# A change to a kernel

A Trainium2 kernel in Tile. Each change is traced through the code before it is run; then its result is given, and at the end why.

## The reference

~~~python
import math
import jax, jax.numpy as jnp
from jax import lax
import numpy as np
D_MODEL = 1024
BATCH = 1
SEQ = 2048
DEPTH = 1
DEC_BATCH = 1
DEC_SEQ = 32
PAST_LEN = 1024
CHUNK = 64
N_HEADS = 8
N_KV = 2
HEAD_DIM = 128
ATT_W = N_HEADS * HEAD_DIM
KV_W = N_KV * HEAD_DIM
ROT_FRAC = 4
ROPE_THETA = 500000.0
IDX_HEADS = 8
IDX_DIM = 64
TOPK_MAX = 256
CONV_W = 3
CONV_DIM = D_MODEL
Q_BLOCK = 128
EPS = 1e-6
SPLIT_SIZES = (ATT_W, KV_W, KV_W, ATT_W, IDX_HEADS * IDX_DIM, IDX_DIM, IDX_HEADS,
               CONV_DIM, CONV_DIM, CONV_DIM, CONV_DIM, D_MODEL, D_MODEL)
PROJ_W = 4 * ATT_W // 2 + 2 * KV_W + IDX_HEADS * IDX_DIM + IDX_DIM + IDX_HEADS + 4 * CONV_DIM + 2 * D_MODEL
kernel_name = "hybrid_streaming_dsa_shortconv_step"
def rms_norm(x, g):
    xf = x.astype(jnp.float32)
    y = xf * lax.rsqrt(jnp.mean(xf * xf, axis=-1, keepdims=True) + EPS)
    return (y * g.astype(jnp.float32)).astype(x.dtype)
def partial_rope(x, pos):
    dh = x.shape[-1]
    rot = dh // ROT_FRAC
    half = rot // 2
    inv = ROPE_THETA ** (-2.0 * jnp.arange(half, dtype=jnp.float32) / rot)
    ang = pos.astype(jnp.float32)[:, None] * inv[None, :]
    cos = jnp.cos(ang)[:, None, :]
    sin = jnp.sin(ang)[:, None, :]
    xr = x[..., :rot].astype(jnp.float32)
    x1, x2 = xr[..., :half], xr[..., half:]
    out = jnp.concatenate([x1 * cos - x2 * sin, x2 * cos + x1 * sin], axis=-1)
    return jnp.concatenate([out.astype(x.dtype), x[..., rot:]], axis=-1)
def sparse_attention(q, qi, wi, q_pos, k, v, ki, k_pos, topk):
    B, Q = q.shape[0], q.shape[1]
    logits = jnp.einsum('bqhd,bsd->bqhs', qi, ki).astype(jnp.float32) * (IDX_DIM ** -0.5)
    score = jnp.einsum('bqh,bqhs->bqs', wi.astype(jnp.float32) * (IDX_HEADS ** -0.5),
                       jax.nn.relu(logits))
    admissible = (k_pos[None, :] // CHUNK) <= (q_pos[:, None] // CHUNK)
    score = jnp.where(admissible[None], score, -jnp.inf)
    _, idx = lax.top_k(score, topk)
    valid = admissible[jnp.arange(Q)[None, :, None], idx]
    bidx = jnp.arange(B)[:, None, None]
    kg = k[bidx, idx]
    vg = v[bidx, idx]
    qg = q.reshape(B, Q, N_KV, N_HEADS // N_KV, HEAD_DIM)
    s = jnp.einsum('bqhgd,bqkhd->bqhgk', qg, kg).astype(jnp.float32) * (HEAD_DIM ** -0.5)
    s = jnp.where(valid[:, :, None, None, :], s, -jnp.inf)
    p = jax.nn.softmax(s, axis=-1).astype(v.dtype)
    o = jnp.einsum('bqhgk,bqkhd->bqhgd', p, vg)
    return o.reshape(B, Q, ATT_W)
def encoder_layer(x, c, pos, past_k, past_v, past_ki, conv_state,
                  w_ada, b_ada, norm_g, w_in, q_norm_g, k_norm_g, conv_w, w_pa, w_pb, w_out):
    B, T, _ = x.shape
    P = past_k.shape[1]
    mod = jax.nn.silu(c) @ w_ada + b_ada
    shift, scale, gate = jnp.split(mod, 3, axis=-1)
    h = rms_norm(x, norm_g) * (1.0 + scale[:, None, :]) + shift[:, None, :]
    proj = h @ w_in
    (q, k, v, za, qi, ki, wi, u, bg, cg, zb, ga, gb) = jnp.split(
        proj, list(np.cumsum(SPLIT_SIZES)[:-1]), axis=-1)
    q = partial_rope(rms_norm(q.reshape(B, T, N_HEADS, HEAD_DIM), q_norm_g), pos)
    k = partial_rope(rms_norm(k.reshape(B, T, N_KV, HEAD_DIM), k_norm_g), pos)
    v = v.reshape(B, T, N_KV, HEAD_DIM)
    qi = partial_rope(qi.reshape(B, T, IDX_HEADS, IDX_DIM), pos)
    ki = partial_rope(ki[:, :, None, :], pos)[:, :, 0, :]
    k_all = jnp.concatenate([past_k, k], axis=1)
    v_all = jnp.concatenate([past_v, v], axis=1)
    ki_all = jnp.concatenate([past_ki, ki], axis=1)
    L = P + T
    k_pos = jnp.arange(L, dtype=jnp.int32)
    topk = min(TOPK_MAX, L // 4)
    qb = min(Q_BLOCK, T)
    nb = T // qb
    def to_blocks(a):
        return jnp.moveaxis(a.reshape((B, nb, qb) + a.shape[2:]), 1, 0)
    o = lax.map(lambda args: sparse_attention(args[0], args[1], args[2], args[3],
                                              k_all, v_all, ki_all, k_pos, topk),
                (to_blocks(q), to_blocks(qi), to_blocks(wi), pos.reshape(nb, qb)))
    o = jnp.moveaxis(o, 0, 1).reshape(B, T, ATT_W)
    a_out = (o * jax.nn.silu(za)) @ w_pa
    cv = cg * u
    cp = jnp.concatenate([conv_state, cv], axis=1)
    y_conv = conv_w[0] * cp[:, 0:T]
    for j in range(1, CONV_W):
        y_conv = y_conv + conv_w[j] * cp[:, j:j + T]
    b_out = (bg * y_conv * jax.nn.silu(zb)) @ w_pb
    new_conv = cp[:, -(CONV_W - 1):]
    merged = jax.nn.sigmoid(ga) * a_out + jax.nn.sigmoid(gb) * b_out
    y = x + gate[:, None, :] * (merged @ w_out)
    return y, k, v, ki, new_conv
def setup_inputs(seed: int = 0) -> dict:
    key = jax.random.key(seed)
    ks = jax.random.split(key, 20)
    f = jnp.float32
    nrm = lambda k, shape, s: jax.random.normal(k, shape, f) * s
    return {
        "x_prompt": nrm(ks[0], (BATCH, SEQ, D_MODEL), 1.0),
        "x_sample": nrm(ks[1], (DEC_BATCH, DEC_SEQ, D_MODEL), 1.0),
        "cache_k": nrm(ks[2], (DEC_BATCH, PAST_LEN, N_KV, HEAD_DIM), 1.0),
        "cache_v": nrm(ks[3], (DEC_BATCH, PAST_LEN, N_KV, HEAD_DIM), 1.0),
        "cache_idx_k": nrm(ks[4], (DEC_BATCH, PAST_LEN, IDX_DIM), 1.0),
        "state_conv": nrm(ks[5], (DEC_BATCH, CONV_W - 1, CONV_DIM), 1.0),
        "c_prompt": nrm(ks[6], (BATCH, D_MODEL), 1.0),
        "c_sample": nrm(ks[7], (DEC_BATCH, D_MODEL), 1.0),
        "w_ada": nrm(ks[8], (D_MODEL, 3 * D_MODEL), 0.5 * D_MODEL ** -0.5),
        "b_ada": nrm(ks[9], (3 * D_MODEL,), 0.01),
        "norm_g": 1.0 + nrm(ks[10], (D_MODEL,), 0.02),
        "w_in": nrm(ks[11], (D_MODEL, PROJ_W), D_MODEL ** -0.5),
        "q_norm_g": 1.0 + nrm(ks[12], (HEAD_DIM,), 0.02),
        "k_norm_g": 1.0 + nrm(ks[13], (HEAD_DIM,), 0.02),
        "conv_w": nrm(ks[14], (CONV_W, CONV_DIM), CONV_W ** -0.5),
        "w_pa": nrm(ks[15], (ATT_W, D_MODEL), ATT_W ** -0.5),
        "w_pb": nrm(ks[16], (CONV_DIM, D_MODEL), CONV_DIM ** -0.5),
        "w_out": nrm(ks[17], (D_MODEL, D_MODEL), D_MODEL ** -0.5),
    }
def reference(x_prompt, x_sample, cache_k, cache_v, cache_idx_k, state_conv, c_prompt, c_sample,
              w_ada, b_ada, norm_g, w_in, q_norm_g, k_norm_g, conv_w, w_pa, w_pb, w_out):
    dt = x_prompt.dtype
    yp = x_prompt
    for _ in range(DEPTH):
        yp, k_p, v_p, ki_p, conv_p = encoder_layer(
            yp, c_prompt, jnp.arange(SEQ, dtype=jnp.int32),
            jnp.zeros((BATCH, 0, N_KV, HEAD_DIM), dt), jnp.zeros((BATCH, 0, N_KV, HEAD_DIM), dt),
            jnp.zeros((BATCH, 0, IDX_DIM), dt), jnp.zeros((BATCH, CONV_W - 1, CONV_DIM), dt),
            w_ada, b_ada, norm_g, w_in, q_norm_g, k_norm_g, conv_w, w_pa, w_pb, w_out)
    ys = x_sample
    for _ in range(DEPTH):
        ys, k_s, v_s, ki_s, conv_s = encoder_layer(
            ys, c_sample, PAST_LEN + jnp.arange(DEC_SEQ, dtype=jnp.int32),
            cache_k, cache_v, cache_idx_k, state_conv,
            w_ada, b_ada, norm_g, w_in, q_norm_g, k_norm_g, conv_w, w_pa, w_pb, w_out)
    return (yp, ys, k_p, v_p, ki_p, conv_p, k_s, v_s, ki_s, conv_s)
_drawn_inputs = setup_inputs
def setup_inputs(seed=0):
    import zlib
    import numpy as np
    out = dict(_drawn_inputs(seed))
    spreads = {}
    factors = {'cache_k': 7.457,
     'cache_v': 5.783,
     'cache_idx_k': 6.604,
     'state_conv': 2.8,
     'b_ada': 2.865,
     'q_norm_g': 8.0,
     'k_norm_g': 2.766}
    for name, (base, spread) in spreads.items():
        noise = np.random.default_rng([zlib.crc32(name.encode()), seed]).standard_normal(out[name].shape)
        drawn = base * np.exp(spread * noise) if base else spread * noise
        out[name] = __import__('jax').numpy.asarray(drawn.astype(out[name].dtype))
    for name, factor in factors.items():
        out[name] = (out[name] * factor).astype(out[name].dtype)
    return out
~~~

## The kernel

This version passes the check below. Parts that the changes do not touch are left out, as marked.

~~~python
import math
from contextlib import ExitStack
import numpy as np
import concourse.bass as bass
import concourse.tile as tile
from concourse import mybir
from concourse._compat import with_exitstack
F32 = mybir.dt.float32
F32R = mybir.dt.float32r
BF16 = mybir.dt.bfloat16
I32 = mybir.dt.int32
AF = mybir.ActivationFunctionType
ALU = mybir.AluOpType
AX = mybir.AxisListType
PSUM = bass.MemoryType.PSUM
DRAM = bass.MemoryType.DRAM
P = 128
D = 1024
KT = 8
SEQ = 2048
NS = 32
PAST = 1024
LS = PAST + NS
NTOK = SEQ + NS
NB = 16
EPS = 1e-6
SCALE = 128 ** -0.5
NEG = -1e30
INADM = -3.0e38
TAKEN = -3.3e38
HUGE = 3.0e38
# ... lines 32 to 37 stand in the diff
    def __init__(self, **kw):
        self.__dict__.update(kw)
def cuts(n, unit=P, most=4):
    k = n // unit
    parts = []
    m = -(-k // most)
    for i in range(m):
        parts.append((k // m + (1 if i < k % m else 0)) * unit)
    out, o = [], 0
    for w in parts:
        out.append((o, w))
        o += w
    return out
# ... lines 51 to 65 left out
def body(ctx, tc, x_prompt, x_sample, cache_k, cache_v, cache_idx_k, state_conv, c_prompt, c_sample,
# ... lines 67 to 69 left out
    V, S, G, T = nc.vector, nc.scalar, nc.gpsimd, nc.tensor
    load = nc.sync.dma_start
    store = nc.sync.dma_start
    uid = [0]
    def nm(s):
        uid[0] += 1
        return f"{s}_{uid[0]}"
    cp = ctx.enter_context(tc.tile_pool(name="cp", bufs=1))
    dp = ctx.enter_context(tc.tile_pool(name="dp", bufs=1, space=DRAM))
    q_d = dp.tile([NTOK, 1024], F32, name="q_d", tag="q_d")
    k_d = dp.tile([NTOK, 256], F32, name="k_d", tag="k_d")
    v_d = dp.tile([NTOK, 256], F32, name="v_d", tag="v_d")
# ... lines 82 to 84 left out
    z_d = dp.tile([KT, P, NTOK], F32, name="z_d", tag="z_d")
    a_d = dp.tile([KT, P, NTOK], F32, name="a_d", tag="a_d")
# ... lines 87 to 89 left out
    m_d = [dp.tile([P, P * (b + 1)], BF16, name=f"m_d{b}", tag=f"m_d{b}") for b in range(NB)]
    ms_d = dp.tile([NS, LS], BF16, name="ms_d", tag="ms_d")
    ident = cp.tile([P, P], F32, name="ident")
# ... lines 93 to 100 left out
    ones = cp.tile([P, P], F32, name="ones")
# ... lines 102 to 110 left out
    amod = cp.tile([P, KT, 2], F32, name="amod")
    bmod = cp.tile([P, KT, 2], F32, name="bmod")
# ... lines 113 to 122 left out
    def x_rows(t):
        return x_prompt[0, t * P:(t + 1) * P] if t < NB else x_sample[0]
    def rsqrt_mean(dst, ss, n, width, tmp):
        G.tensor_scalar(tmp, ss, 1.0 / n, EPS, ALU.mult, ALU.add)
        G.tensor_tensor(dst, tmp, half[:tmp.shape[0], :width], ALU.pow)
    def split(hi, lo, src, eng=None):
        S.copy(hi, src)
        (eng or V).tensor_tensor(lo, src, hi.bitcast(F32), ALU.subtract)
# ... lines 131 to 135 left out
        pt = env.pst.tile([P, 512], F32, name=nm("pt"), tag="pt")
# ... lines 137 to 141 left out
    def index_steps(env, b, full):
        smp = b == NB
        n = NS if smp else P
        L = LS if smp else P * (b + 1)
        keys = env.kiS if smp else env.kiT
        parts = [(0, 352), (352, 352), (704, 352)] if smp else cuts(L)
        ip, pst, psi, small = env.ip, env.pst, env.psi, env.small
        st = {}
        steps = []
        def prep(g):
            qd = ip.tile([P, 4, 2, 64], F32, name=nm("qd"), tag="qd", bufs=2)
            src = qi_d[b * P:b * P + n, 256 * g:256 * g + 256].rearrange("t (h d) -> t h d", h=4)
            load(qd[:n, :, 0, :], src)
            load(qd[:n, :, 1, :], src)
            qh = st["qh"] = ip.tile([P, 4, P], F32R, name=nm("qh"), tag="qh", bufs=2)
            ql = st["ql"] = ip.tile([P, 4, P], F32R, name=nm("ql"), tag="ql", bufs=2)
            pt = pst.tile([P, 4, P], F32, name=nm("pt"), tag="pt")
            for h in range(4):
                T.transpose(pt[:, h, :n], qd[:n, h].rearrange("p a d -> p (a d)"), ident[:n, :n])
            split(qh[:, :, :n], ql[:, :, :n], pt[:, :, :n])
            if g == 0:
                st["sc"] = ip.tile([P, SEQ], F32, name=nm("sc"), tag="sc", bufs=2)
        def score(h, o, w):
            qh, ql, sc = st["qh"], st["ql"], st["sc"]
            pi = psi.tile([P, 512], F32, name=nm("pi"), tag="pi")
# ... lines 167 to 179 left out
        def close():
            if not smp:
                V.memset(st["sc"][0:64, L - 64:L], INADM)
# ... lines 183 to 188 left out
            mb = ip.tile([P, SEQ], F32, name=nm("low"), tag="low").bitcast(BF16)
            V.tensor_scalar(mb[:n, :L], st["sc"][:n, :L], TAKEN, NEG, ALU.is_gt, ALU.mult)
# ... lines 191 to 198 left out
        p_ = 257.0 / l0
# ... lines 200 to 204 left out
            ga = st["low"] = ip.tile([P, SEQ], F32, name=nm("low"), tag="low")
# ... lines 206 to 219 left out
            V.tensor_scalar(st["low"][:n, :L], st["sc"][:n, :L], t, None, ALU.is_ge, ALU.add, accum_out=dst)
# ... lines 221 to 230 left out
        def pick():
            w, sc, low = st["w"], st["sc"], st["low"]
# ... lines 233 to 266 left out
            V.tensor_scalar(low[:n, :L], low[:n, :L], kk, None, ALU.is_le)
            V.scalar_tensor_tensor(low[:n, :L], sc[:n, :L], v, low[:n, :L], ALU.is_equal, ALU.mult)
            V.scalar_tensor_tensor(low[:n, :L], sc[:n, :L], v, low[:n, :L], ALU.is_gt, ALU.add)
            mb = sc[:, :SEQ].bitcast(BF16)
            V.tensor_scalar(mb[:n, :L], low[:n, :L], 1.0, -NEG, ALU.subtract, ALU.mult)
            store(ms_d if smp else m_d[b], mb[:n, :L])
        def late(f):
            with tc.high_priority(-LATE):
                f()
        steps.append((0.1, lambda: late(bracket)))
        for i in range(ROUNDS):
# ... lines 278 to 283 stand in the diff
        hp = p1.enter_context(tc.tile_pool(name="hp", bufs=1))
        wp = p1.enter_context(tc.tile_pool(name="wp", bufs=2))
        fp = p1.enter_context(tc.tile_pool(name="fp", bufs=1))
# ... lines 287 to 299 stand in the diff
            row = small()
            V.tensor_copy(row[:2, :256], pa[:2, :256])
            for f in range(2):
                o = (i * 2 + f) * 2
                T.transpose(pm[:, o:o + 2], row[:2, f * P:(f + 1) * P], ident[:2, :2])
        def ada_bias(pm, f0, f1):
            V.tensor_tensor(mod[:, f0:f1, :], pm[:, 2 * f0:2 * f1].rearrange("p (f v) -> p f v", v=2),
                            vecs[:, f0:f1].unsqueeze(2).to_broadcast([P, f1 - f0, 2]), ALU.add)
        def start():
            pt = pst.tile([P, 512], F32, name=nm("pt"), tag="pt")
            T.transpose(pt[:, :88], raw, ident[:88, :88])
            V.tensor_copy(vecs, pt[:, :88])
            ct = small()[:, :16]
            S.activation(ct, vecs[:, 56:72], AF.Tanh, scale=0.5)
# ... lines 314 to 321 stand in the diff
            V.memset(tail, 0.0)
            V.tensor_copy(tail[:, :, 2:4].rearrange("p k j -> p j k"), vecs[:, 72:88].rearrange("p (j k) -> p j k", j=2))
# ... lines 324 to 330 stand in the diff
            pt = pst.tile([P, 512], F32, name=nm("pt"), tag="pt")
            T.transpose(pt[:16, :P], gt, ident)
            gs = small()
            V.tensor_copy(gs[:16, :P], pt[:16, :P])
            store(gate_d.rearrange("v (f p) -> (v f) p", p=P), gs[:16, :P])
        def tables():
            load(rowc, rows_in.rearrange("(o d) -> o d", o=1).broadcast_to([P, 32]))
            load(ropet[:, 0:NB, :], rope[0:SEQ, :].rearrange("(t p) c -> p t c", p=P))
            load(ropet[:NS, 16, :], rope[SEQ:, :])
            load(gq, q_norm_g.rearrange("(o d) -> o d", o=1).broadcast_to([P, P]))
# ... lines 341 to 372 stand in the diff
        for ct in range(KT):
            for nme, c0 in (("za", CZA), ("ga", CGA), ("gb", CGB), ("cg", CCG), ("u", CU), ("bg", CBG), ("zb", CZB)):
                FEAT.append((nme, ct, c0 + ct * P))
        wseq = ([c for _, c in TOK] + [[(c0, P)] for _, _, c0 in FEAT]) * 2
        wraw, wspl = {}, {}
        def w_load(i):
            if i in wraw or i >= len(wseq):
                return
            r, o = [], 0
            for (c0, w) in wseq[i]:
                for a in range(0, w, P):
                    b_ = min(P, w - a)
                    rt = wp.tile([P, KT, P], F32, name=nm("wr"), tag="wr", bufs=3)
                    load(rt[:, :, :b_], w_in[:, c0 + a:c0 + a + b_].rearrange("(kt p) c -> p kt c", p=P))
                    r.append((rt, o, b_))
                    o += b_
            wraw[i] = r
# ... lines 390 to 414 left out
        def norm_stage1(pm, n):
            sq = small()
# ... lines 417 to 436 left out
                    pm = psm.tile([P, 512], F32, name=nm("pm"), tag="pm")
# ... lines 438 to 487 left out
        def feat_steps(hb, w0):
# ... lines 489 to 493 left out
            def emit(i, j):
# ... lines 495 to 497 left out
                pm = psm.tile([P, 512], F32, name=nm("pm"), tag="pm")
# ... lines 499 to 508 left out
                        cv = st["cv"] = fp.tile([P, 1060], F32, name=nm("cv"), tag="cv")
# ... lines 510 to 514 left out
                elif nme == "u":
                    cv = st["cv"]
# ... lines 517 to 534 left out
                elif nme == "zb":
                    y = st["y"]
                    th = small()
# ... lines 538 to 542 left out
                else:
                    if j == 0:
                        st["gt", i] = fp.tile([P, 1056], F32, name=nm("gt"), tag="gt", bufs=2)
# ... lines 546 to 549 left out
                    if last:
                        dst = {"za": z_d, "ga": ga_d, "gb": gb_d}[nme]
                        store(dst[ct, :, tb:tb + ntk], g[:, :ntk])
            nf = len(FEAT)
            todo = [(i, j) for i in range(nf - 2) for j in range(len(chunks))]
            todo += [(i, j) for j in range(len(chunks)) for i in (nf - 2, nf - 1)]
            for i, j in todo:
                steps.append((1.0, lambda i=i, j=j: emit(i, j)))
            return steps
        def early_masks():
            for b in range(2):
                mb = ip.tile([P, SEQ], F32, name=nm("low"), tag="low").bitcast(BF16)
# ... lines 562 to 580 stand in the diff
                side.append((4, gate_rows))
                side.append((1, early_masks))
            else:
                ck = ip.tile([P, 8, 64], F32, name="ck", tag="qd", bufs=2)
# ... lines 585 to 592 stand in the diff
        cl = small()
# ... lines 594 to 606 stand in the diff
            vlo = kp.tile([P, NB, 256], F32R, name="vlo")
            def kv_tile(ksrc, vsrc, j, n):
                kt_ = ap_.tile([P, 512], F32, name=nm("kv"), tag="kv")
                load(kt_[:n, 0:256], ksrc)
                load(kt_[:n, 256:512], vsrc)
                split(vhi[:n, j, :], vlo[:n, j, :], kt_[:n, 256:512])
                pt = pst.tile([P, 512], F32, name=nm("pt"), tag="pt")
                for g in range(2):
# ... lines 615 to 654 stand in the diff
                            for k, (o, w) in enumerate(grp):
                                T.matmul(ps[:, k, :w], st["qh"][:, col:col + P], khi[:, g, o:o + w], start=True, stop=False)
                                T.matmul(ps[:, k, :w], st["qh"][:, col:col + P], klo[:, g, o:o + w], start=False, stop=False)
                                T.matmul(ps[:, k, :w], st["ql"][:, col:col + P], khi[:, g, o:o + w], start=False, stop=True)
                            o, w = grp[0]
                            if len(grp) == 2 and grp[1][1] == w:
                                ops = [(ps[:, :, :w], o, 2, w)]
# ... lines 662 to 704 stand in the diff
                    dg = ap_.tile([P, 2, 256], F32R, name=nm("dg"), tag="dg")
                    for k in range(2):
                        G.tensor_tensor(dg[:, k, :].rearrange("p (i q) -> p i q", i=2), ident.unsqueeze(1).to_broadcast([P, 2, P]),
# ... lines 708 to 746 stand in the diff
            gp = p3.enter_context(tc.tile_pool(name="gp", bufs=1))
            ep = p3.enter_context(tc.tile_pool(name="ep", bufs=2))
            psm = p3.enter_context(tc.tile_pool(name="psm3", bufs=6, space=PSUM))
            gate = gp.tile([P, 2, D], F32, name="gate")
            for v in range(2):
                load(gate[:, v, :], gate_d[v:v + 1, :].broadcast_to([P, D]))
            def w_get(src, c0, w):
                rt = wp.tile([P, KT, 256], F32, name=nm("wr"), tag="wr")
                load(rt[:, :, :w], src[:, c0:c0 + w].rearrange("(kt p) c -> p kt c", p=P))
                hi = wp.tile([P, KT, 256], F32R, name=nm("wh"), tag="wh")
                lo = wp.tile([P, KT, 256], F32R, name=nm("wl"), tag="wl")
# ... lines 758 to 760 left out
            for (t0, gn) in groups:
# ... lines 762 to 773 left out
                for c in range(KT):
# ... lines 775 to 779 left out
                    for nme, w_ in (("a", w_pa), ("b", w_pb)):
# ... lines 781 to 783 left out
                        for (o, w) in halves:
                            ps = psm.tile([P, 512], F32, name=nm("ps"), tag="ps")
# ... lines 786 to 792 left out
                tl = [(i * P, P) for i in range(4)] + ([(512, NS)] if gn > 512 else [])
                for cc in range(4):
                    whi, wlo = w_get(w_out, cc * 256, 256)
                    for (o, n) in tl:
                        smp = o == 512
                        xsrc = x_sample[0] if smp else x_prompt[0, t0 + o:t0 + o + n]
                        ydst = y_s[0] if smp else y_p[0, t0 + o:t0 + o + n]
                        xt = ep.tile([P, 256], F32, name=nm("x"), tag="x", bufs=4)
                        load(xt[:n], xsrc[:, cc * 256:(cc + 1) * 256])
                        ps = psm.tile([P, 512], F32, name=nm("ps"), tag="ps")
                        for kt in range(KT):
                            T.matmul(ps[:n, :256], mh[:, kt, o:o + n], whi[:, kt, :], start=(kt == 0), stop=False)
                            T.matmul(ps[:n, :256], mh[:, kt, o:o + n], wlo[:, kt, :], start=False, stop=False)
                            T.matmul(ps[:n, :256], ml[:, kt, o:o + n], whi[:, kt, :], start=False, stop=(kt == KT - 1))
                        yt = ep.tile([P, 256], F32, name=nm("yt"), tag="yt", bufs=4)
                        V.tensor_tensor(yt[:n], ps[:n, :256], gate[:n, 1 if smp else 0, cc * 256:(cc + 1) * 256], ALU.mult)
                        V.tensor_tensor(yt[:n], yt[:n], xt[:n], ALU.add)
                        store(ydst[:, cc * 256:(cc + 1) * 256], yt[:n])
    def general():
        with ExitStack() as pg:
            ip = pg.enter_context(tc.tile_pool(name="gip", bufs=1))
            psi = pg.enter_context(tc.tile_pool(name="gpsi", bufs=2, space=PSUM))
# ... lines 815 to 821 stand in the diff
                kt_ = ip.tile([P, 64], F32, name=nm("gk"), tag="gk", bufs=2)
                if t <= NB:
                    load(kt_[:n], ki_d[t * P:t * P + n, :])
                    idx_key(env, kiT if t < NB else kiS, t * P if t < NB else PAST, kt_[:n], n)
                else:
                    j = t - NB - 1
                    load(kt_, cache_idx_k[0, j * P:(j + 1) * P, :])
                    idx_key(env, kiS, j * P, kt_, P)
# ... lines 830 to 838 stand in the diff
    with tc.tile_pool(name="flp", bufs=1, space=PSUM) as flp:
        pf = flp.tile([P, 512], F32, name="pf")
        T.matmul(pf[:1, 0:1], flag, ones[:, 0:1], start=True, stop=True)
        V.tensor_copy(fi, pf[:1, 0:1])
    rv = nc.values_load(fi[0:1, 0:1], min_val=0, max_val=20 * P)
    with tc.If(rv > 0):
        general()
_INS = ["x_prompt", "x_sample", "cache_k", "cache_v", "cache_idx_k", "state_conv", "c_prompt", "c_sample",
        "w_ada", "b_ada", "norm_g", "w_in", "q_norm_g", "k_norm_g", "conv_w", "w_pa", "w_pb", "w_out"]
_OUTS = [(1, SEQ, D), (1, NS, D), (1, SEQ, 2, P), (1, SEQ, 2, P), (1, SEQ, 64), (1, 2, D),
         (1, NS, 2, P), (1, NS, 2, P), (1, NS, 64), (1, 2, D)]
def _consts():
# ... lines 851 to 858 left out
    rows = np.zeros(32, np.float32)
# ... lines 860 to 862 left out
def kernel(**inputs):
# ... lines 864 to 869 left out
    for name, a in src.items():
        a = np.ascontiguousarray(a)
        arrays[f"in_{name}_dram"] = a
        args.append(nc.dram_tensor(f"in_{name}_dram", a.shape, mybir.dt.from_np(a.dtype), kind="ExternalInput").ap())
    for i, shape in enumerate(_OUTS):
        args.append(nc.dram_tensor(f"out_{i}_dram", shape, F32, kind="ExternalOutput").ap())
# ... lines 876 to 879 left out
~~~

## The check

Each version is built for the chip and then run in the instruction-level simulator with its race detector on. The run must end, and the outputs must be finite and agree with the reference within bounds. A version can fail by a data race, a semaphore race, a deadlock, NaN or inf, wrong values, a read of memory that it has not written, or a refusal by the build. The simulator fills memory that was never written with NaN and refuses most reads of bytes that still belong to an earlier tile. Tile gives a tile its slot at its first write; tiles of one tag take their slots in the order in which the code first writes them, while other ready work may be reordered; a deadlock over slots is found when the kernel is built.

## Change 1, to the kernel above

~~~diff
--- before.py
+++ after.py
@@ -32,6 +32,7 @@
 ROUNDS = 11
 LATE = 4000
 ACT_EVERY = 2
+AHEAD = 2
 CQ, CK, CV, CZA, CQI, CKI, CWI = 0, 1024, 1280, 1536, 2560, 3072, 3136
 CU, CBG, CCG, CZB, CGA, CGB = 3144, 4168, 5192, 6216, 7240, 8264
 class Env:
@@ -278,6 +279,83 @@
             steps.append((L / 1000.0, lambda i=i: late(lambda: bisect(i))))
         steps.append((9 * L / 1000.0, lambda: late(pick)))
         return steps
+    def sample_steps(env):
+        steps = []
+        def group(g):
+            st = {}
+            parts = [(0, 512), (512, 512), (1024, 32)]
+            def rows(src_c, src_n, c):
+                t = env.small()
+                if c < 2:
+                    load(t.rearrange("p (j d) -> p j d", j=4), src_c[0, 512 * c:512 * c + 512, g, :].rearrange("(j p) d -> p j d", p=P))
+                else:
+                    load(t[:NS, 0:P], src_n[SEQ:, g * P:(g + 1) * P])
+                return t
+            def prep():
+                box = env.ip.tile([P, SEQ], F32, name=nm("box"), tag="sc", bufs=2)
+                st["s"], st["q"], st["m"] = box[:, 0:LS], box[:, LS:LS + P], box[:, LS + P:LS + P + LS // 2].bitcast(BF16)
+                for h in range(4):
+                    load(st["m"][h * NS:(h + 1) * NS, :], ms_d)
+                q = env.small()
+                load(q[:NS], q_d[SEQ:, 512 * g:512 * g + 512])
+                pt = env.pst.tile([P, 512], F32, name=nm("pt"), tag="pt")
+                for h in range(4):
+                    T.transpose(pt[:, h * NS:(h + 1) * NS], q[:NS, h * P:(h + 1) * P], ident[:NS, :NS])
+                S.copy(st["q"], pt[:, :P])
+                st["w"] = env.ip.tile([P, 64], F32, name=nm("w"), tag="w", bufs=2)
+            def logits(c):
+                o, n = parts[c]
+                kr = rows(cache_k, k_d, c)
+                pt = env.pst.tile([P, 512], F32, name=nm("pt"), tag="pt")
+                for j in range(-(-n // P)):
+                    m = min(P, n - j * P)
+                    T.transpose(pt[:, j * P:j * P + m], kr[:m, j * P:(j + 1) * P], ident[:m, :m])
+                kt_ = env.small()
+                S.copy(kt_[:, :n], pt[:, :n])
+                ps = env.psi.tile([P, 512], F32, name=nm("ps"), tag="pi")
+                T.matmul(ps[:, :n], st["q"], kt_[:, :n], start=True, stop=True)
+                w = st["w"]
+                V.tensor_tensor_reduce(st["s"][:, o:o + n], ps[:, :n], st["m"][:, o:o + n], 1.0, -3.0e38 if c == 0 else w[:, c - 1:c], ALU.add, ALU.max, w[:, c:c + 1])
+            def softmax():
+                w = st["w"]
+                V.tensor_scalar(w[:, 3:4], w[:, 2:3], -SCALE, None, ALU.mult)
+                S.activation(st["s"], st["s"], AF.Exp, bias=w[:, 3:4], scale=SCALE, accum_out=w[:, 4:5])
+                V.reciprocal(w[:, 5:6], w[:, 4:5])
+                st["po"] = env.psm.tile([P, 512], F32, name=nm("po"), tag="pm")
+            def weigh(c):
+                o, n = parts[c]
+                vr = rows(cache_v, v_d, c)
+                pt = env.pst.tile([P, 512], F32, name=nm("pt"), tag="pt")
+                nj = -(-n // P)
+                for j in range(nj):
+                    m = min(P, n - j * P)
+                    T.transpose(pt[:m, j * P:(j + 1) * P], st["s"][:, o + j * P:o + j * P + m], ident)
+                m = min(P, n)
+                p_ = env.small()
+                S.copy(p_[:m, :nj * P], pt[:m, :nj * P])
+                for j in range(nj):
+                    m = min(P, n - j * P)
+                    T.matmul(st["po"][:, 0:P], vr[:m, j * P:(j + 1) * P], p_[:m, j * P:(j + 1) * P], start=(c == 0 and j == 0), stop=(c == 2))
+            def close():
+                po = st["po"]
+                dg = env.small()
+                V.tensor_scalar(dg[:, 0:P], ident, st["w"][:, 5:6], None, ALU.mult)
+                T.matmul(po[:, P:2 * P], ones, dg[:, 0:P], start=True, stop=True)
+                load(dg[:, P:2 * P].rearrange("p (h q) -> p h q", h=4), z_d[4 * g:4 * g + 4, :, SEQ:].rearrange("h p t -> p h t"))
+                a = env.small()
+                V.tensor_tensor(a[:, 0:P], dg[:, P:2 * P], po[:, P:2 * P], ALU.mult)
+                V.tensor_tensor(a[:, 0:P], a[:, 0:P], po[:, 0:P], ALU.mult)
+                store(a_d[4 * g:4 * g + 4, :, SEQ:].rearrange("h p t -> p h t"), a[:, 0:P].rearrange("p (h q) -> p h q", h=4))
+            steps.append((1.0, prep))
+            for c in range(3):
+                steps.append((1.5, lambda c=c: logits(c)))
+            steps.append((1.0, softmax))
+            for c in range(3):
+                steps.append((1.5, lambda c=c: weigh(c)))
+            steps.append((1.0, close))
+        group(0)
+        group(1)
+        return steps
     pix = ExitStack()
     ip = pix.enter_context(tc.tile_pool(name="ip", bufs=1))
     with ExitStack() as p1:
@@ -287,13 +365,18 @@
         psm = p1.enter_context(tc.tile_pool(name="psm", bufs=4, space=PSUM))
         psi = p1.enter_context(tc.tile_pool(name="psi", bufs=2, space=PSUM))
         pst = p1.enter_context(tc.tile_pool(name="pst", bufs=2, space=PSUM))
-        hhi = hp.tile([P, KT, 1056], F32R, name="hhi")
-        hlo = hp.tile([P, KT, 1056], F32R, name="hlo")
+        adas = [hp.tile([P, KT * 1056], F32, name=f"ada{i}", tag=("hhi", "hlo")[i]) for i in range(2)]
+        def ada_buf(i):
+            if i < 8:
+                return adas[i // 4][:, (i % 4) * 2048:(i % 4) * 2048 + 2048].rearrange("p (k c) -> p k c", k=KT)
+            return ip.tile([P, KT, 256], F32, name=nm("wada"), tag=("sc", "sc", "low")[i % 3], bufs=(2, 2, 1)[i % 3])
+        def ada_load(i):
+            w = ada_buf(i)
+            load(w, w_ada[:, i * 256:(i + 1) * 256].rearrange("(kt p) c -> p kt c", p=P))
+            return w
         kiT = hp.tile([P, SEQ], F32R, name="kiT")
         kiS = hp.tile([P, LS], F32R, name="kiS")
-        def ada(i, pm):
-            w = ip.tile([P, KT, 256], F32, name=nm("wada"), tag=("sc", "sc", "low")[i % 3], bufs=(2, 2, 1)[i % 3])
-            load(w, w_ada[:, i * 256:(i + 1) * 256].rearrange("(kt p) c -> p kt c", p=P))
+        def ada(i, pm, w):
             pa = psm.tile([P, 512], F32, name=nm("pa"), tag="pm")
             for kt in range(KT):
                 T.matmul(pa[:2, :256], cs[:, kt, :], w[:, kt, :], start=(kt == 0), stop=(kt == KT - 1))
@@ -314,8 +397,8 @@
             V.scalar_tensor_tensor(ct, ct, 1.0, vecs[:, 56:72], ALU.add, ALU.mult)
             V.tensor_scalar(cs.rearrange("p k v -> p v k"), ct.rearrange("p (v k) -> p v k", v=2), 0.5, None, ALU.mult)
             pm = psi.tile([P, 512], F32, name=nm("pm"), tag="pi")
-            for i in (0, 4, 1, 5, 2, 6, 3, 7):
-                ada(i, pm)
+            for i in ADA:
+                ada(i, pm, adaw[i])
             ada_bias(pm, 0, 16)
             V.tensor_copy(bmod, mod[:, 0:8, :])
             V.scalar_tensor_tensor(amod, mod[:, 8:16, :], 1.0, vecs[:, 24:32].unsqueeze(2).to_broadcast([P, 8, 2]), ALU.add, ALU.mult)
@@ -324,7 +407,7 @@
         def gate_rows():
             pm = psi.tile([P, 512], F32, name=nm("pm"), tag="pi")
             for i in range(8, 12):
-                ada(i, pm)
+                ada(i, pm, ada_load(i))
             ada_bias(pm, 16, 24)
             gt = small()[:, :16]
             V.tensor_scalar(gt.rearrange("p (v f) -> p f v", v=2), mod[:, 16:24, :], 0.25, None, ALU.mult)
@@ -341,32 +424,31 @@
             load(gk, k_norm_g.rearrange("(o d) -> o d", o=1).broadcast_to([P, P]))
         def small(w=512, rows=P):
             return fp.tile([P, 512], F32, name=nm("sm"), tag="sm", bufs=5)
-        def mk_h(tiles):
-            pairs = [tiles[i:i + 2] for i in range(0, len(tiles), 2)]
-            for pi, pr in enumerate(pairs):
-                xs = []
-                for xi, (t, n, off) in enumerate(pr):
-                    xtag = ("gt", "gt", "y", "cv")[2 * (pi % 2) + xi]
-                    xt = fp.tile([P, D], F32, name=nm("x"), tag=xtag, bufs=1 if xtag == "cv" else 2)
-                    load(xt[:n, :D], x_rows(t))
-                    sq = fp.tile([P, D], BF16, name=nm("sq"), tag="sq")
-                    st = fp.tile([P, 4], F32, name=nm("st"), tag="st", bufs=4)
-                    S.activation(sq[:n, :D], xt[:n, :D], AF.Square, accum_out=st[:n, 0:1])
-                    rsqrt_mean(st[:n, 2:3], st[:n, 0:1], float(D), 1, st[:n, 1:2])
-                    V.tensor_scalar(xt[:n, :D], xt[:n, :D], st[:n, 2:3], None, ALU.mult)
-                    xs.append(xt)
-                n0 = pr[0][1]
-                tot = sum(n for _, n, _ in pr)
-                off = pr[0][2]
-                vsel = 0 if pr[0][0] < NB else 1
-                for kt in range(KT):
-                    pt = (pst, psi)[kt % 2].tile([P, 512], F32, name=nm("pt"), tag=("pt", "pi")[kt % 2])
-                    for i, (t, n, _) in enumerate(pr):
-                        T.transpose(pt[:, i * P:i * P + n], xs[i][:n, kt * P:(kt + 1) * P], ident[:n, :n])
-                    f = small()
-                    V.tensor_scalar(f[:, :tot], pt[:, :tot], amod[:, kt, vsel:vsel + 1], bmod[:, kt, vsel:vsel + 1], ALU.mult, ALU.add)
-                    split(hhi[:, kt, off:off + tot], hlo[:, kt, off:off + tot], f[:, :tot], eng=(V, G)[kt % 2])
-        env = Env(ip=ip, fp=fp, pst=pst, psi=psi, small=small, kiT=kiT, kiS=kiS)
+        def x_rows_in(pi, pr):
+            xs = []
+            for xi, (t, n, off) in enumerate(pr):
+                xtag = ("gt", "gt", "y", "cv")[2 * (pi % 2) + xi]
+                xt = fp.tile([P, D], F32, name=nm("x"), tag=xtag, bufs=1 if xtag == "cv" else 2)
+                load(xt[:n, :D], x_rows(t))
+                sq = fp.tile([P, D], BF16, name=nm("sq"), tag="sq")
+                st = fp.tile([P, 4], F32, name=nm("st"), tag="st", bufs=4)
+                S.activation(sq[:n, :D], xt[:n, :D], AF.Square, accum_out=st[:n, 0:1])
+                rsqrt_mean(st[:n, 2:3], st[:n, 0:1], float(D), 1, st[:n, 1:2])
+                V.tensor_scalar(xt[:n, :D], xt[:n, :D], st[:n, 2:3], None, ALU.mult)
+                xs.append(xt)
+            return xs
+        def mk_h(pr, xs):
+            tot = sum(n for _, n, _ in pr)
+            off = pr[0][2]
+            vsel = 0 if pr[0][0] < NB else 1
+            for kt in range(KT):
+                pt = (pst, psi)[kt % 2].tile([P, 512], F32, name=nm("pt"), tag=("pt", "pi")[kt % 2])
+                for i, (t, n, _) in enumerate(pr):
+                    T.transpose(pt[:, i * P:i * P + n], xs[i][:n, kt * P:(kt + 1) * P], ident[:n, :n])
+                f = small()
+                V.tensor_scalar(f[:, :tot], pt[:, :tot], amod[:, kt, vsel:vsel + 1], bmod[:, kt, vsel:vsel + 1], ALU.mult, ALU.add)
+                split(hhi[:, kt, off:off + tot], hlo[:, kt, off:off + tot], f[:, :tot], eng=(V, G)[kt % 2])
+        env = Env(ip=ip, fp=fp, pst=pst, psi=psi, psm=psm, small=small, kiT=kiT, kiS=kiS)
         TOK = [("i0", [(CQI, 256), (CWI, 8)]), ("i1", [(CQI + 256, 320)]), ("k", [(CK, 256)]), ("v", [(CV, 256)])]
         TOK += [(f"q{i}", [(CQ + 256 * i, 256)]) for i in range(4)]
         FEAT = []
@@ -562,19 +644,34 @@
                 V.memset(mb[:, :P * (b + 1)], 0.0)
                 V.memset(mb[0:64, P * (b + 1) - 64:P * (b + 1)], NEG)
                 store(m_d[b], mb[:, :P * (b + 1)])
-        start()
         nw = len(TOK) + len(FEAT)
+        ADA = (0, 4, 1, 5, 2, 6, 3, 7)
+        adaw = {}
         for hb in range(2):
             tiles = [(hb * 8 + i, P, i * P) for i in range(8)]
             if hb:
                 tiles.append((NB, NS, 1024))
-            w_load(hb * nw)
-            mk_h(tiles[:2])
+            pairs = [tiles[i:i + 2] for i in range(0, len(tiles), 2)]
+            if hb == 0:
+                for i in ADA[:5]:
+                    adaw[i] = ada_load(i)
+                xs = x_rows_in(0, pairs[0])
+                for i in ADA[5:]:
+                    adaw[i] = ada_load(i)
+                w_load(0)
+                start()
+                hhi = hp.tile([P, KT, 1056], F32R, name="hhi", tag="hhi")
+                hlo = hp.tile([P, KT, 1056], F32R, name="hlo", tag="hlo")
+            else:
+                w_load(nw)
+                xs = x_rows_in(0, pairs[0])
+            mk_h(pairs[0], xs)
             w_split(hb * nw)
-            w_load(hb * nw + 1)
             if hb == 0:
                 tables()
-            mk_h(tiles[2:])
+            for pi in range(1, len(pairs)):
+                mk_h(pairs[pi], x_rows_in(pi, pairs[pi]))
+            w_load(hb * nw + 1)
             tok_phase(tiles, hb * nw)
             side = []
             if hb == 0:
@@ -585,8 +682,10 @@
                 load(ck, cache_idx_k[0].rearrange("(j p) d -> p j d", p=P))
                 for j in range(8):
                     side.append((0.2, lambda j=j: idx_key(env, kiS, j * P, ck[:, j, :], P)))
-            for b in (range(2, 8) if hb == 0 else range(8, 17)):
+            for b in ([2, 3, 4, 5, 6, 7] if hb == 0 else [16, 8, 9, 10, 11, 12, 13, 14, 15]):
                 side += index_steps(env, b, False)
+                if b == 10:
+                    side += sample_steps(env)
             weave(feat_steps(hb, hb * nw + len(TOK)), side)
         pt = pst.tile([P, 512], F32, name=nm("pt"), tag="pt")
         T.transpose(pt[:32, :P], cvlast, ident)
@@ -594,13 +693,13 @@
         V.tensor_copy(cl[:32, :P], pt[:32, :P])
         store(conv_p[0].rearrange("j (k p) -> (j k) p", p=P), cl[0:16, :P])
         store(conv_s[0].rearrange("j (k p) -> (j k) p", p=P), cl[16:32, :P])
-    def attention():
+    def attention(ipx=None):
         with ExitStack() as p2:
             kp = p2.enter_context(tc.tile_pool(name="kp", bufs=1))
             ap_ = p2.enter_context(tc.tile_pool(name="ap", bufs=2))
             psq = p2.enter_context(tc.tile_pool(name="psq", bufs=2, space=PSUM))
-            pst = p2.enter_context(tc.tile_pool(name="pst2", bufs=2, space=PSUM))
-            pso = p2.enter_context(tc.tile_pool(name="pso", bufs=2, space=PSUM))
+            pst = p2.enter_context(tc.tile_pool(name="pst2", bufs=3, space=PSUM))
+            pso = p2.enter_context(tc.tile_pool(name="pso", bufs=1, space=PSUM))
             khi = kp.tile([P, 2, SEQ], F32R, name="khi")
             klo = kp.tile([P, 2, SEQ], F32R, name="klo")
             vhi = kp.tile([P, NB, 256], F32R, name="vhi")
@@ -615,40 +714,42 @@
                     T.transpose(pt[:, g * P:g * P + n], kt_[:n, g * P:(g + 1) * P], ident[:n, :n])
                 src = pt[:, 0:256].rearrange("p (g s) -> p g s", g=2)[:, :, :n]
                 split(khi[:, :, j * P:j * P + n], klo[:, :, j * P:j * P + n], src)
+            count = [0]
             def block(b):
-                smp = b == NB
-                n = NS if smp else P
-                L = LS if smp else P * (b + 1)
+                L = P * (b + 1)
                 r0 = b * P
                 st = {}
-                nj = 9 if smp else b + 1
-                parts = [(0, 352), (352, 352), (704, 352)] if smp else cuts(L)
+                nj = b + 1
+                parts = cuts(L)
                 groups = [parts[i:i + 2] for i in range(0, len(parts), 2)]
                 def prep():
                     q = ap_.tile([P, 1024], F32, name=nm("q"), tag="q", bufs=1)
-                    load(q[:n], q_d[r0:r0 + n, :])
+                    load(q, q_d[r0:r0 + P, :])
                     mk = st["mk"] = ap_.tile([P, SEQ], BF16, name=nm("mk"), tag="mk")
-                    if smp:
-                        for h in range(4):
-                            load(mk[h * NS:(h + 1) * NS, :L], ms_d)
-                    else:
-                        load(mk[:, :L], m_d[b])
+                    load(mk[:, :L], m_d[b])
                     qh = ap_.tile([P, 8 * P], F32R, name=nm("qh"), tag="qh")
                     ql = ap_.tile([P, 8 * P], F32R, name=nm("ql"), tag="ql")
                     for g in range(2):
                         pt = pst.tile([P, 512], F32, name=nm("pt"), tag="pt")
                         for h in range(4):
-                            T.transpose(pt[:, h * n:(h + 1) * n], q[:n, (4 * g + h) * P:(4 * g + h + 1) * P], ident[:n, :n])
-                        split(qh[:, g * 4 * n:(g + 1) * 4 * n], ql[:, g * 4 * n:(g + 1) * 4 * n], pt[:, :4 * n])
+                            T.transpose(pt[:, h * P:(h + 1) * P], q[:, (4 * g + h) * P:(4 * g + h + 1) * P], ident)
+                        split(qh[:, g * 512:(g + 1) * 512], ql[:, g * 512:(g + 1) * 512], pt)
                     st["qh"], st["ql"] = qh, ql
                 def qk(pr):
                     if pr == 0:
                         prep()
-                    sm = ap_.tile([P, 2, SEQ], F32, name=nm("s"), tag="s")
-                    sc = ap_.tile([P, 24], F32, name=nm("sc"), tag="sc", bufs=4)
+                    sc = ap_.tile([P, 24], F32, name=nm("sc"), tag="sc", bufs=5)
+                    g = pr // 2
+                    sms = []
+                    spare = count[0] % 3 == 2 and count[0] > 6 and ipx is not None
+                    count[0] += 1
                     for i in range(2):
+                        if spare:
+                            sm = ipx.tile([P, SEQ], F32, name=nm("s"), tag="sc", bufs=2)
+                        else:
+                            sm = ap_.tile([P, SEQ], F32, name=nm("s"), tag="s", bufs=4)
+                        sms.append(sm)
                         col = (2 * pr + i) * P
-                        g = i if smp else pr // 2
                         ci = 0
                         for grp in groups:
                             ps = psq.tile([P, 2, 512], F32, name=nm("ps"), tag="ps")
@@ -662,43 +763,35 @@
                             else:
                                 ops = [(ps[:, k:k + 1, :w], o, 1, w) for k, (o, w) in enumerate(grp)]
                             for src, o, nn, w in ops:
-                                out = sm[:, i, o:o + nn * w].rearrange("p (a b) -> p a b", a=nn)
+                                out = sm[:, o:o + nn * w].rearrange("p (a b) -> p a b", a=nn)
                                 mk = st["mk"][:, o:o + nn * w].rearrange("p (a b) -> p a b", a=nn)
                                 V.tensor_tensor_reduce(out, src, mk, 1.0, -3.0e38 if ci == 0 else sc[:, i * 8 + ci - 1:i * 8 + ci], ALU.add, ALU.max, sc[:, i * 8 + ci:i * 8 + ci + 1])
                                 ci += 1
                         c1 = i * 8 + ci - 1
                         V.tensor_scalar(sc[:, 16 + i:17 + i], sc[:, c1:c1 + 1], -SCALE, None, ALU.mult)
-                        S.activation(sm[:, i, :L], sm[:, i, :L], AF.Exp, bias=sc[:, 16 + i:17 + i], scale=SCALE, accum_out=sc[:, 18 + i:19 + i])
+                        S.activation(sm[:, :L], sm[:, :L], AF.Exp, bias=sc[:, 16 + i:17 + i], scale=SCALE, accum_out=sc[:, 18 + i:19 + i])
                     V.reciprocal(sc[:, 20:22], sc[:, 18:20])
-                    st[pr] = (sm, sc)
+                    st[pr] = (sms, sc)
                 def pv(pr):
-                    sm, sc = st.pop(pr)
+                    sms, sc = st.pop(pr)
                     po = pso.tile([P, 512], F32, name=nm("po"), tag="po")
-                    po2 = pso.tile([P, 512], F32, name=nm("po"), tag="po") if smp else None
+                    g = pr // 2
                     for j0 in range(0, nj, 2):
                         js = list(range(j0, min(j0 + 2, nj)))
-                        m = P if not smp else min(P, L - j0 * P)
                         pt = pst.tile([P, 512], F32, name=nm("pt"), tag="pt")
                         for jj, j in enumerate(js):
-                            m = min(P, L - j * P)
                             for i in range(2):
-                                T.transpose(pt[:m, (2 * jj + i) * P:(2 * jj + i + 1) * P], sm[:, i, j * P:j * P + m], ident)
+                                T.transpose(pt[:, (2 * jj + i) * P:(2 * jj + i + 1) * P], sms[i][:, j * P:(j + 1) * P], ident)
                         w = 256 * len(js)
-                        m = min(P, L - j0 * P)
                         th = ap_.tile([P, 512], F32R, name=nm("th"), tag="th", bufs=3)
                         tl = ap_.tile([P, 512], F32R, name=nm("tl"), tag="tl", bufs=3)
-                        split(th[:m, :w], tl[:m, :w], pt[:m, :w])
+                        split(th[:, :w], tl[:, :w], pt[:, :w])
                         for jj, j in enumerate(js):
-                            first, last = j == 0, j == nj - 1
-                            if smp:
-                                prs = [((po, po2)[i][:, 0:P], i, slice(2 * jj * P + i * P, 2 * jj * P + (i + 1) * P)) for i in range(2)]
-                            else:
-                                prs = [(po[:, 0:256], pr // 2, slice(2 * jj * P, 2 * jj * P + 256))]
-                            for (oc, g, pc) in prs:
-                                vh_, vl_ = vhi[:m, j, g * P:(g + 1) * P], vlo[:m, j, g * P:(g + 1) * P]
-                                T.matmul(oc, vh_, th[:m, pc], start=first, stop=False)
-                                T.matmul(oc, vh_, tl[:m, pc], start=False, stop=False)
-                                T.matmul(oc, vl_, th[:m, pc], start=False, stop=last)
+                            pc = slice(256 * jj, 256 * jj + 256)
+                            vh_, vl_ = vhi[:, j, g * P:(g + 1) * P], vlo[:, j, g * P:(g + 1) * P]
+                            T.matmul(po[:, 0:256], vh_, th[:, pc], start=(j == 0), stop=False)
+                            T.matmul(po[:, 0:256], vh_, tl[:, pc], start=False, stop=False)
+                            T.matmul(po[:, 0:256], vl_, th[:, pc], start=False, stop=(j == nj - 1))
                     rr = ap_.tile([P, 4], F32R, name=nm("rr"), tag="rr")
                     G.tensor_copy(rr[:, 0:2], sc[:, 20:22])
                     G.tensor_tensor(rr[:, 2:4], sc[:, 20:22], rr[:, 0:2].bitcast(F32), ALU.subtract)
@@ -708,39 +801,28 @@
                                         rr[:, 2 * k:2 * k + 2].bitcast(F32).unsqueeze(2).to_broadcast([P, 2, P]), ALU.mult)
                     T.matmul(po[:, 256:512], ones_r, dg[:, 0, :], start=True, stop=False)
                     T.matmul(po[:, 256:512], ones_r, dg[:, 1, :], start=False, stop=True)
-                    hs = slice(0, 8) if smp else slice(2 * pr, 2 * pr + 2)
+                    hs = slice(2 * pr, 2 * pr + 2)
                     z = ap_.tile([P, 256], F32, name=nm("z"), tag="z", bufs=3)
-                    load(z.rearrange("p (h q) -> p h q", h=8 if smp else 2), z_d[hs, :, r0:r0 + n].rearrange("h p t -> p h t"))
+                    load(z.rearrange("p (h q) -> p h q", h=2), z_d[hs, :, r0:r0 + P].rearrange("h p t -> p h t"))
                     a = ap_.tile([P, 256], F32, name=nm("a"), tag="a", bufs=3)
                     zr = ap_.tile([P, 256], F32, name=nm("zr"), tag="zr")
                     V.tensor_tensor(zr, z, po[:, 256:512], ALU.mult)
-                    if smp:
-                        for i, pp in enumerate((po, po2)):
-                            V.tensor_tensor(a[:, i * P:(i + 1) * P], zr[:, i * P:(i + 1) * P], pp[:, 0:P], ALU.mult)
-                    else:
-                        V.tensor_tensor(a, zr, po[:, 0:256], ALU.mult)
-                    store(a_d[hs, :, r0:r0 + n].rearrange("h p t -> p h t"), a.rearrange("p (h q) -> p h q", h=8 if smp else 2))
-                npair = 1 if smp else 4
-                return [(lambda pr=pr: qk(pr), lambda pr=pr: pv(pr)) for pr in range(npair)]
-            prev = None
-            for b in range(17):
-                if b == 16:
-                    if prev is not None:
-                        prev()
-                        prev = None
-                    ck = cache_k[0].rearrange("t h d -> t (h d)")
-                    cv_ = cache_v[0].rearrange("t h d -> t (h d)")
-                    for j in range(8):
-                        kv_tile(ck[j * P:(j + 1) * P, :], cv_[j * P:(j + 1) * P, :], j, P)
-                    kv_tile(k_d[SEQ:, :], v_d[SEQ:, :], 8, NS)
-                else:
-                    kv_tile(k_d[b * P:(b + 1) * P, :], v_d[b * P:(b + 1) * P, :], b, P)
+                    V.tensor_tensor(a, zr, po[:, 0:256], ALU.mult)
+                    store(a_d[hs, :, r0:r0 + P].rearrange("h p t -> p h t"), a.rearrange("p (h q) -> p h q", h=2))
+                return [(lambda pr=pr: qk(pr), lambda pr=pr: pv(pr)) for pr in range(4)]
+            have = 0
+            pend = []
+            for b in (4, 0, 5, 1, 6, 2, 7, 3, 8, 9, 10, 11, 12, 13, 14, 15):
+                while have <= b:
+                    kv_tile(k_d[have * P:(have + 1) * P, :], v_d[have * P:(have + 1) * P, :], have, P)
+                    have += 1
                 for qk, pv in block(b):
                     qk()
-                    if prev is not None:
-                        prev()
-                    prev = pv
-            prev()
+                    pend.append(pv)
+                    if len(pend) > AHEAD:
+                        pend.pop(0)()
+            for pv in pend:
+                pv()
     def outputs():
         with ExitStack() as p3:
             wp = p3.enter_context(tc.tile_pool(name="wp3", bufs=2))
@@ -815,7 +897,8 @@
             pst = pg.enter_context(tc.tile_pool(name="gpst", bufs=2, space=PSUM))
             kiT = ip.tile([P, SEQ], F32R, name="gkiT")
             kiS = ip.tile([P, LS], F32R, name="gkiS")
-            env = Env(ip=ip, fp=ip, pst=pst, psi=psi, kiT=kiT, kiS=kiS,
+            psm = pg.enter_context(tc.tile_pool(name="gpsm", bufs=2, space=PSUM))
+            env = Env(ip=ip, fp=ip, pst=pst, psi=psi, psm=psm, kiT=kiT, kiS=kiS,
                       small=lambda: ip.tile([P, 512], F32, name=nm("gs"), tag="gs", bufs=4))
             for t in range(25):
                 n = NS if t == NB else P
@@ -830,9 +913,11 @@
             for b in range(2, 17):
                 for _, f in index_steps(env, b, True):
                     f()
+            for _, f in sample_steps(env):
+                f()
         attention()
         outputs()
-    attention()
+    attention(ip)
     pix.close()
     outputs()
     fi = cp.tile([1, 1], I32, name="fi")
~~~

### Trace

1. Hunks in order.
- `AHEAD = 2`: a constant for the attention pipeline.
- `sample_steps(env)`: new fp32 attention for the 32 sample tokens. It uses tags `sc`, `w`, `sm`, `pt`, `pi`, `pm`, reads `ms_d`, `q_d`, `k_d`, `v_d`, `z_d` and the caches, and writes `a_d[..., SEQ:]`.
- `adas`, `ada_buf`, `ada_load`: w_ada staging in the slots of tags `hhi` and `hlo`.
- `ada(i, pm, w)`, `start`, `gate_rows`: the weight tile is passed in.
- `x_rows_in` / `mk_h`: the old `mk_h` split in two; `env` gains `psm`.
- Main loop: new load order, `hhi`/`hlo` made after `start()`, block 16 first in half 1, `sample_steps` put after block 10.
- `attention(ipx)`: sample block removed; pst 3 and pso 1; `s` as four [P, SEQ] tiles; spare pairs from `ip` tag `sc`; block order 4,0,5,1,...; pv delayed by two.
- `general`: pool `gpsm`, and `sample_steps` after the index blocks.

2. PSUM banks. Phase 1 is 4 + 2 + 2 = 8, unchanged. Attention: psq has two tiles of 4 KiB, 4 banks, plus pst 3, plus pso 1, total 8. General: 2 + 2 + 2 = 6. All fit.

3. Ada staging. `adas[i // 4]` has 8448 fp32 per partition, and four pieces of 2048 end at 8192. Tag `hhi` has one slot, and `hhi` is first written by `split` in `mk_h`, which needs `amod`, made by `start()` after `for i in ADA`. Every ada read precedes that write in code, and the slot frees after those reads. Indices 8 to 11 go through `ip` tags `low`, `sc`, `sc`, `low`, as before. `hhi` is assigned in the enclosing scope before `mk_h(pairs[0], xs)` runs. Nothing breaks there.

4. x rows. Pair 0 takes two `gt`, pair 1 takes `y` and `cv`, pair 2 `gt` again. Pair 2's load comes after `mk_h(pairs[1], ...)` in the code and only needs pair 0 freed. Half 1's fifth pair is tile 16 alone, with off 1024 and n 32, ending at 1056. The old tags are kept, so this closes.

5. Attention pipeline: can four `s` slots deadlock with lag 2? Calls are qk0, qk1, qk2, pv0. qk2's reduces need a free `s` slot, held until pv0's transposes finish. pv0 takes `pt`, `th`, `tl`, `po`, `rr`, `dg`, `z`, `a`, `zr`, none of which has an earlier first write waiting on qk2's `s` tiles. `prep`'s `pt` tiles need only q. So pv0 is ready work and may run first, and no cycle exists. `sc` has 5 slots for at most 3 live pairs. Spares start at count 8 and recur each third pair, so an earlier spare pair is already popped in code when the next is first written.

6. Block order. Block 4 first loads key tiles 0 to 4; block 0 then uses tile 0, and block 5 adds tile 5. `while have <= b` covers each need.

7. Operands of `sample_steps`. The box: s is 0..1056, q 1056..1184, m 1184..1712 fp32, which is 1056 bf16; below 2048. The reduce has one PSUM input and SBUF output, legal. Chunk 2 uses m = 32: `pt[:32, 0:128]` from `s[:, 1024:1056]`, and `vr[:32, 0:128]`, which is loaded by `t[:NS, 0:P]`. Matmuls take K = 32 on both sides. Sound.

8. The `po` bank. The value group uses columns 0..128 with one start. Then `po[:, P:2 * P]` gets `start=True`. The Trainium skill's PSUM page says such a matmul clears the bits over the whole bank, not the data; the first group is complete, so its columns stay readable. `po` keeps one of four `pm` slots across the weigh steps, while feature steps use the free ones, and weigh itself needs no further `pm`.

9. Producers of what `sample_steps` reads, in code order. `ms_d` comes from block 16's `pick`, first in half 1's list: written before. `q_d`, `k_d`, `v_d` at SEQ on come from `tok_phase(tiles, hb * nw)`, whose tiles include NB, called before `weave`. What of `z_d`? `close` loads `z_d[4 * g:4 * g + 4, :, SEQ:]`.

10. The writer of `z_d` is `emit`: `dst = {"za": z_d, ...}[nme]` and `store(dst[ct, :, tb:tb + ntk], ...)`. Half 0 covers tokens 0..1023; sample columns 2048..2079 come only from half 1's feature steps. FEAT runs `for ct in range(KT)` over za, ga, gb, cg, u, bg, zb, so za of ct is feature 7·ct of 56: 0, 7, 14, 21, 28, 35, 42, 49. `todo` follows that order.

11. Where does `close` fall among them? It is a side step: `weave(feat_steps(...), side)`. The body of `weave` is not printed; each step carries a cost, which suggests an even spread. Printed costs of a block are about 11·L/1000 + 9·L/1000 = 20·L/1000. Before the sample: L = 1056, 1152, 1280, 1408, sum 4896, cost about 98. After it: 1536, 1664, 1792, 1920, 2048, sum 8960, about 179. Each group costs 1 + 4.5 + 1 + 4.5 + 1 = 12. The total is about 303 with the keys.

12. Group 0's close falls near (98 + 2 + 12)/303 = 37 percent, feature 20 or 21, about where za of ct 3 stands. Group 1's close falls near 41 percent, feature 23, but it reads ct 4 to 7, whose za are features 28, 35, 42 and 49. The score costs are unprinted, but score counts per block are 3 or 4 parts, 12 of 31 parts ahead of the sample, so the share stays near 40 percent. For group 1 to be right, its close would have to come after feature 49, about 88 percent.

13. Can Tile mend it? Dependencies are drawn from code order: a load coded before the store becomes an earlier reader, and the later store waits on it. So there is no race, and the load takes bytes no one has written. These are DRAM-tile bytes, not an earlier tile's, so the NaN fill is what the load reads.

14. Propagation. In the code, `V.tensor_tensor(a[:, 0:P], dg[:, P:2 * P], po[:, P:2 * P], ALU.mult)` takes what the load brings; `a` is stored in `a_d[4:8, :, SEQ:]`, and `outputs` projects it into `y_s`. The removed sample block read `z_d` in the attention phase, after every feature step. In `general` the z columns are complete, but that path runs only when `rv > 0`.

15. Remaining: `general` passes `psm`, and its `small` takes no argument, matching `env.small()`. Nothing further is found.

16. Ranking: the early `z_d` read in group 1's `close` is fixed by code order on any even weave, and is met before anything else. It should surface as NaN on the way to `y_s`. The doubt is the unprinted `weave`: if it kept side steps to the end, the read would be good. A report as an unwritten read is the next likeliest form.

Verdict before the run: it produces NaN or inf (chance of passing: 17 in 100).

### Result

The version produced NaN or inf.

~~~text
NonfiniteError: z_d_66 has 4096 nan elements, 25%
~~~

## Trying a fix

Steps 10 to 13 found the early `z_d` read. One `close` loads 16384 elements; 4096, 25%, is one head of 128 by 32. Likely group 0 misses ct 3, and group 1 would follow. All eight za features must precede both closes; heading `FEAT` with them leaves the sample steps in place.

~~~diff
--- before.py
+++ after.py
@@ -452,7 +452,7 @@
         TOK = [("i0", [(CQI, 256), (CWI, 8)]), ("i1", [(CQI + 256, 320)]), ("k", [(CK, 256)]), ("v", [(CV, 256)])]
         TOK += [(f"q{i}", [(CQ + 256 * i, 256)]) for i in range(4)]
-        FEAT = []
+        FEAT = [("za", ct, CZA + ct * P) for ct in range(KT)]
         for ct in range(KT):
-            for nme, c0 in (("za", CZA), ("ga", CGA), ("gb", CGB), ("cg", CCG), ("u", CU), ("bg", CBG), ("zb", CZB)):
+            for nme, c0 in (("ga", CGA), ("gb", CGB), ("cg", CCG), ("u", CU), ("bg", CBG), ("zb", CZB)):
                 FEAT.append((nme, ct, c0 + ct * P))
         wseq = ([c for _, c in TOK] + [[(c0, P)] for _, _, c0 in FEAT]) * 2
~~~

The za features become 0 to 7. Three heads present in the failed load show that at least feature 14 had been emitted before it, so all of `z_d` should now be written first. `FEAT` keeps 56 entries, `wseq` follows it, and bg and zb of ct 7 stay last. The risk is a left-out line of `emit` that relies on the old order, or a later fault in the sample attention that the NaN hid; both look smaller than the gain. Chance of passing: 84 in 100.

The patched version passed the check.

The run confirms that the early `z_d` read is gone; the patched version was not run on a chip. The patch cures the fault by writing za first and keeps the sample steps in place. "All eight za features must precede both closes" is too strong: each `close` reads four heads. The order still rests on the unprinted `weave`; calling `sample_steps` after block 15 is another place, untested.

## Why change 1 failed

Tile takes the dependence between a load and a store of the same bytes from code order, so each `close` must be coded after the last za store of its four heads. Before the change `z_d` was loaded in `attention()`, after all feature steps. A chip would be harmed too: the load would take whatever the DRAM held, so the sample output could not be relied on (not run).

The trace in hindsight. The cause was reached in steps 10 to 13, and their recount holds. On the places that step 12 gives, step 16 is false in "is met before anything else", said of group 1: at feature 23 none of `ct` 4 to 7 is stored, which would give 16384 NaN elements, not 4096. Group 0, left open in step 12, is the likely first. Steps 11 and 12 rested on the unprinted `weave` and score costs; the result settles that side steps do not all wait for the end, and the patched version's pass fits the order they drew.

To carry over. When work is moved from a later phase into steps interleaved with the producers of its inputs, place each load against the last store of every slice it reads, for each group separately.
